# A change to a kernel

A Trainium2 kernel in raw Bass. Each change is traced through the code before it is run; then its result is given, and at the end why.

## The inputs

From the reference program:

~~~python
D_MODEL = 1024
BATCH = 1
SEQ = 512
DEPTH = 2
N_A_LAYERS = DEPTH // 2
N_B_LAYERS = DEPTH - N_A_LAYERS
CHUNK = 128
GMLP_WIDTH = 2 * D_MODEL
GMLP_GROUPS = 16
GMLP_GROUP_DIM = GMLP_WIDTH // GMLP_GROUPS
N_HEADS = 16
HEAD_DIM = D_MODEL // N_HEADS
Q_BLOCK = 128
FFN_HIDDEN = -(-8 * D_MODEL // (3 * 256)) * 256
EPS = 1e-6
DEPTH_2 = 1
D_PLE = 256
M_HEADS = 4
M_QK = 128
M_V = 256
M_WIDTH = M_HEADS * M_V
M_CHUNK = 64
CONV_W = 4
A_HEADS = 8
A_DH = 64
A_WIDTH = A_HEADS * A_DH
IDX_HEADS = 8
IDX_DH = 64
TOPK_MAX = 256
REL_BUCKETS = 32
REL_MAX_DIST = 128
D_MIX = M_WIDTH + A_WIDTH
PROJ_SIZES = [
    M_HEADS * M_QK,
    M_HEADS * M_QK,
    M_WIDTH,
    M_WIDTH,
    M_WIDTH,
    2 * M_HEADS,
    A_WIDTH,
    A_WIDTH,
    A_WIDTH,
    A_WIDTH,
    IDX_HEADS * IDX_DH,
    IDX_DH,
    IDX_HEADS,
]
PROJ_TOTAL = int(sum(PROJ_SIZES))
SPLIT_POINTS = [int(v) for v in np.cumsum(PROJ_SIZES)[:-1]]
_drawn_inputs = setup_inputs
def setup_inputs(seed=0):
    out = dict(first_inputs(seed))
    for name, value in second_inputs(seed + 1).items():
        if name != "x":
            out[name + "_2"] = value
    return out
def setup_inputs(seed=0):
    import zlib
    import numpy as np
    out = dict(_drawn_inputs(seed))
    spreads = {}
    factors = {'pre_mix_g': 2.991,
     'post_ffn_g': 2.735,
     'a_b_in': 8.0,
     'a_ln_g': 8.0,
     'a_ln_b': 48.082,
     'kv_ada_b': 7.92,
     'kv_norm_g': 3.852,
     'k_norm_g': 8.0,
     'b_q_norm_g': 6.575,
     'rel_bias_2': 3.218,
     'm_norm_2': 3.551}
    for name, (base, spread) in spreads.items():
        noise = np.random.default_rng([zlib.crc32(name.encode()), seed]).standard_normal(out[name].shape)
        drawn = base * np.exp(spread * noise) if base else spread * noise
        out[name] = __import__('jax').numpy.asarray(drawn.astype(out[name].dtype))
    for name, factor in factors.items():
        out[name] = (out[name] * factor).astype(out[name].dtype)
    return out
~~~

## The kernel

This version passes the check below. Parts that the changes do not touch are left out, as marked.

~~~python
from contextlib import ExitStack
import numpy as np
import concourse.bass as bass
from concourse import mybir
from concourse.alu_op_type import AluOpType as ALU
F32 = mybir.dt.float32
F32R = mybir.dt.float32r
ACT = mybir.ActivationFunctionType
ds = bass.ds
P = 128
T = 512
NB = T // P
D = 1024
# ... lines 14 to 18 left out
NH, DH = 16, 64
MH, MQK, MV = 4, 128, 256
AH = 8
# ... lines 22 to 27 left out
COLS = 256
KU = 4
RING = 4
REL_BUCKETS, REL_MAX_DIST = 32, 128
ADA_PE = 2
ADA_SETUP = 8
# ... lines 34 to 39 left out
V_PART = 4
TAIL = 4
UROW = 640
REL_COPIES = 32
O_MQ, O_MV, O_MO, O_MZ = 0, 1024, 2048, 3072
O_IF, O_AQ, O_AV, O_AZ, O_IXQ, O_IXK, O_IXW = 4096, 4104, 5128, 5640, 6152, 6664, 6728
def distance_buckets():
# ... lines 47 to 49 left out
    scale = np.float32(np.log(REL_MAX_DIST / exact))
# ... lines 51 to 53 left out
class Stage:
    def __init__(self, name, iters, kchunks, reader, token_major=False, second=None, wide=False):
# ... lines 56 to 62 left out
        self.groups = 2 * iters
STAGES = [
# ... lines 65 to 67 left out
    Stage("gate", 2, DC, "act"), Stage("fox_out", 1, DC, "dve", True, wide=True),
    Stage("gu1", 11, DC, "dve"), Stage("down1", 1, FC, "dve", True, wide=True),
    Stage("ixq", 1, DC, "act"), Stage("mqk", 2, DC, "act"), Stage("mv", 2, DC, "act", True),
    Stage("aqk", 2, DC, "act"), Stage("av", 1, DC, "act", True),
# ... lines 72 to 74 left out
def number_stages():
    unit = group = 0
    count = {"act": 0, "dve": 0}
    for s in STAGES:
        s.unit0, s.group0, s.read0 = unit, group, count[s.reader]
        unit += s.per_body * s.iters
        group += s.groups
        count[s.reader] += s.groups
        assert group % 2 == 0
    return {s.name: s for s in STAGES}
def build_program(nc, io):
    S = number_stages()
    ctx = ExitStack()
    with ctx:
        def sem(name):
            return ctx.enter_context(nc.semaphore(name))
        base = 16512
        cursor = [base]
        def place(name, shape, dt=F32, at=None):
            size = int(np.prod(shape[1:])) * 4
            if at is None:
                at = cursor[0]
                cursor[0] += (size + 31) // 32 * 32
            return nc.alloc_sbuf_tensor_at(name, shape, dt, offset=at)
        K = 1024
# ... lines 100 to 131 left out
        sq_at = cursor[0]
# ... lines 133 to 142 left out
        rel = place("rel", [REL_BUCKETS, AH])
        best = place("best", [P, 8])
        spacer = place("spacer", [P, 8])
        negmax = place("negmax", [P, 2, NB])
# ... lines 147 to 149 left out
        ph = cursor[0]
# ... lines 151 to 166 left out
        rows = place("rows", [P, 3, P], at=ph + 80 * K)
        c_row = place("c_row", [DC, P], at=ph + 81 * K + K // 2)
        act_hi = place("act_hi", [P, FC, T], F32R, at=ph)
        act_lo = place("act_lo", [P, FC, T], F32R, at=ph + 44 * K)
        xs_down = place("xs_down", [P, NB, D], at=ph + 16 * K)
        k_fox = place("k_fox", [P, DC, T], at=ph)
        q_fox = place("q_fox", [P, DC, T], at=ph + 16 * K)
        v_fox = place("v_fox", [P, NB, D], at=ph + 32 * K)
        gate = place("gate", [P, DC, T], at=ph + 48 * K)
# ... lines 176 to 182 stand in the diff
        gl_f = place("gl_f", [16, 5, T], at=ph + 83 * K)
        wf_raw = place("wf_raw", [P, DC, P], at=ph + 68 * K)
        wf_lo = place("wf_lo", [P, DC, P], F32R, at=ph + 68 * K)
        wf_hi = place("wf_hi", [P, DC, P], F32R, at=ph + 72 * K)
        og_hi = place("og_hi", [P, DC, T], F32R, at=ph)
        og_lo = place("og_lo", [P, DC, T], F32R, at=ph + 16 * K)
        xs_fox = place("xs_fox", [P, NB, D], at=ph + 48 * K)
        x_kept = place("x_kept", [P, DC, T], at=ph + 48 * K)
        mq = place("mq", [P, MH, T], at=ph)
# ... lines 192 to 196 left out
        aq = place("aq", [P, 4, T], at=ph + 50 * K)
        ak = place("ak", [P, 4, T], at=ph + 58 * K)
        av = place("av", [P, NB, AH * 64], at=ph + 66 * K)
# ... lines 200 to 202 left out
        p_in = place("p_in", [P, NB, DPLE], at=ph + 82 * K)
        XW, X_IF, X_FG, X_IW = 2 * P, P, P + 32, P + 64
        xw_raw = place("xw_raw", [P, DC, XW], at=ph)
        xw_lo = place("xw_lo", [P, DC, XW], F32R, at=ph)
        xw_hi = place("xw_hi", [P, DC, XW], F32R, at=ph + 87 * K)
        xpad = place("xpad", [P, 2, 516], at=ph + 87 * K + 4608)
        m_e = place("m_e", [P, 1280], at=ph + 92 * K)
        m_s = place("m_s", [P, 2, 1280], at=h_at + 5 * K + K // 2)
        hm = place("hm", [P, NB, MH * MV], at=h_at + 16 * K)
# ... lines 212 to 218 stand in the diff
        mix_lo = place("mix_lo", [P, 12, T], F32R, at=ph + 50 * K)
        pt_hi = place("pt_hi", [P, 2, T], F32R, at=ph + 24 * K)
        pt_lo = place("pt_lo", [P, 2, T], F32R, at=ph + 28 * K)
        row_u = place("row_u", [AH, UROW], at=ph + 92 * K)
        one_hot = place("one_hot", [REL_BUCKETS, UROW], at=ph + 44 * K)
        acc = ctx.enter_context(nc.psum_tensor("acc", [P, 2, 2, T], F32))
        ms = ctx.enter_context(nc.psum_tensor("ms", [P, T], F32))
        ada_ps = ctx.enter_context(nc.psum_tensor("ada_ps", [P, T], F32))
        aux = ctx.enter_context(nc.psum_tensor("aux", [P, 2, T], F32))
# ... lines 228 to 231 left out
        acc_read = {"act": sem("acc_read_act"), "dve": sem("acc_read_dve")}
# ... lines 233 to 253 left out
        kq_ready, sw_zero, sw_split_hi, sw_split, f_ps, f_read = (sem(n) for n in (
            "kq_ready", "sw_zero", "sw_split_hi", "sw_split", "f_ps", "f_read"))
# ... lines 256 to 260 left out
            "xpad_zero", "xpad_ready", "conv_ready", "conv_used", "u_ps"))
        y_ps = sem("y_ps")
        row_u_ready, dmask_ready, mz_ready, ogate_ready, fg_ready, em_ready = (sem(n) for n in (
            "row_u_ready", "dmask_ready", "mz_ready", "ogate_ready", "fg_ready", "em_ready"))
        mt_ps, mt_ready, mk_scaled, gb_ps, gb_ready, qk_ps = (sem(n) for n in (
            "mt_ps", "mt_ready", "mk_scaled", "gb_ps", "gb_ready", "qk_ps"))
        m_e_ready, m_s_ready, num_ps, r_ready, hm_sq, hm_ready = (sem(n) for n in (
            "m_e_ready", "m_s_ready", "num_ps", "r_ready", "hm_sq", "hm_ready"))
        mix_t, p_t, bdiag_ready, gain_ps, out_ready, hm_std, hm_scaled, diag_ready, ada_first_ps, v_norm_act, ln_ready, gain_ready = (sem(n) for n in (
# ... lines 270 to 279 stand in the diff
                for i in range(first, n):
                    body(i)
            else:
                with eng.Fori(first, n) as i:
                    body(i)
        def unit_no(st, i, j, x):
            return st.unit0 + i * st.per_body + (len(st.units[0]) if j else 0) + x
        def slot_of(st, i, j, x):
# ... lines 288 to 300 left out
        def columns(w, c0, step):
            def src(i, j, k0, nk, dst):
                c = c0 + step * 2 * i + step * j
                return [(dst, w[k0 * P:(k0 + nk) * P, ds(c, COLS)].rearrange("(k p) n -> p k n", p=P))]
            return src
        src_of = {}
        def gu_src(w):
            wv = w.rearrange("(k p) (a f) -> p k a f", p=P, a=2)
            def src(i, j, k0, nk, dst):
                f0 = 256 * i + 128 * j
                return [(dst.rearrange("p k (a f) -> p k a f", a=2)[:, :, a, :], wv[:, k0:k0 + nk, a, ds(f0, P)])
# ... lines 312 to 320 left out
        src_of["q"], src_of["gate"] = columns(io["b_w_qg"][0], 0, COLS), columns(io["b_w_qg"][0], D, COLS)
        src_of["fox_out"] = half_columns(io["b_w_o"][0])
        for name, c0 in (("ixq", O_IXQ), ("mqk", O_MQ), ("mv", O_MV), ("aqk", O_AQ), ("av", O_AV), ("mo", O_MO),
# ... lines 324 to 326 left out
        def ple_src(i, j, k0, nk, dst):
            w = io["w_ple"][0] if j else io["w_ple_gate"][0]
            return [(dst, w[k0 * P:(k0 + nk) * P, ds(256 * i, COLS)].rearrange("(k p) n -> p k n", p=P))]
# ... lines 330 to 353 left out
        def load_group(sp, name, i, j):
            st = S[name]
            for x in range(len(st.units[j])):
                load_unit(sp, st, src_of[name], i, j, x)
        def load_stage(sp, name, ada=None, unroll=False, skip=0):
            st = S[name]
# ... lines 360 to 368 left out
            first = (skip + 1) // 2
            if unroll or st.iters - first <= 1 or st.per_body % RING:
                for i in range(first, st.iters):
                    body(i)
            else:
                with sp.Fori(first, st.iters) as i:
# ... lines 375 to 379 left out
        def bank(b):
            return acc[:, b // 2, b % 2, :]
        OUT_BANKS = [[bank(0), bank(1), bank(2), bank(3)], [aux[:, 0, :], aux[:, 1, :], ms[:], ada_ps[:]]]
        GAIN_BANKS = [(aux[:, 0, :], aux[:, 1, :])] * 2 + [(ms[:], ada_ps[:]), (aux[:, 0, :], aux[:, 1, :])]
        XB_BANKS = [(bank(0), aux[:, 0, :]), (bank(1), aux[:, 1, :]), (aux[:, 0, :], aux[:, 1, :]), (ms[:], ada_ps[:])]
        XT_BANKS = [ms[:], aux[:, 0, :], aux[:, 1, :], bank(2), bank(3)]
        M_BANKS = [aux[:, 0, :], aux[:, 1, :], ada_ps[:], bank(3)]
        def qk_part(s):
            at, width = (0, 1, 2, 1)[s], P * (NB - s)
            return bank(at)[:, T - width:T] if s == NB - 1 else bank(at)[:, 0:width]
        XG_BANKS = [ms[:], ada_ps[:]]
        WIDTH = [P * (b + 1) for b in range(NB)]
# ... lines 392 to 404 stand in the diff
                for e in range(2):
                    sp.wait_ge(a["mb_ready"], 2 * i + e + 1)
                    for rows, ap in source(2 * i + e):
                        sp.dma_start(a["rb"][rows, e, :], ap).then_inc(a["rb_in"][e], 16)
            times(sp, a["pairs"], body, unroll=a["toeplitz"])
        def attention_pool(pool, a):
            pool.nop().then_inc(a["mb_ready"], 2)
            def body(i):
# ... lines 413 to 419 stand in the diff
                        lo = (NB - 1 - b) * P if a["toeplitz"] else 0
# ... lines 421 to 493 stand in the diff
                            last = pe.transpose(out[:, c:c + P], a["p"][:, e, OFF[b] + s * P:OFF[b] + (s + 1) * P], ident[:])
                            c += P
                    last.then_inc(a["t_ps"], 1)
            def values(h):
                pe.wait_ge(a["pt_act"], h + 2)
                pe.wait_ge(a["pt_dve"], 2 * h + 4)
                pe.wait_ge(a["o_read"], h + 2)
# ... lines 501 to 536 stand in the diff
                for n, s in ((0, 0), (2, 2)):
                    dve.wait_ge(a["t_ps"], 3 * h + 7 + n)
                    dve.tensor_copy(a["pT"][:, PT_OFF[s]:PT_OFF[s] + TW[s]], T_BANKS[n][0][:, 0:TW[s]]).then_inc(a["pt_dve"], 1)
                dve.reciprocal(rowinv[:, e, :], rowsum[:, e, :]).then_inc(a["sum_read"], 1)
                dve.drain()
            def outputs(h, e):
                dve.wait_ge(a["o_ps"], h + 2)
# ... lines 544 to 557 stand in the diff
                outputs(n - 1, 1)
            attention_loop(dve, a, first, step, last)
        def lead(eng, name, split, epilogue, following, unroll=False, started=False):
            st = S[name]
            def body(i):
                if not (started and isinstance(i, int) and i == 0):
                    split(eng, st, i, 1)
                epilogue(st, i, 0)
                split(eng, st, i + 1, 0)
                epilogue(st, i, 1)
            first = 1 if started and st.iters > 1 else 0
            if first:
                body(0)
            times(eng, st.iters - 1, body, unroll or st.per_body % RING != 0, first)
# ... lines 572 to 574 left out
            if following:
                split(eng, S[following], 0, 0, slice(0, 2) if S[following].wide else slice(None))
            epilogue(st, st.iters - 1, 1)
        def lead_ple(eng, split, epilogue):
            st = S["ple"]
# ... lines 580 to 585 left out
        def split_hi(act, st, i, j, units=slice(None)):
            for x, (_, nk) in list(enumerate(st.units[j]))[units]:
                s = slot_of(st, i, j, x)
                act.wait_ge(landed[s], landed_value(st, i, j, x))
                part = slice(0, KU if st.wide else nk)
                act.activation(w_hi[:, s, part, :], raw[:, s, part, :], ACT.Copy).then_inc(w_split_hi, 1)
        def split_lo(eng, st, i, j, units=slice(None)):
            for x, (_, nk) in list(enumerate(st.units[j]))[units]:
                s = slot_of(st, i, j, x)
                eng.wait_ge(w_split_hi, unit_no(st, i, j, x) + 1)
                part = slice(0, KU if st.wide else nk)
                eng.tensor_tensor(w_lo[:, s, part, :], raw[:, s, part, :], w_hi[:, s, part, :].bitcast(F32),
                                  ALU.subtract).then_inc(w_split, 1)
        def tokens_of(b):
            return slice(b * P, (b + 1) * P)
        def block_chunk(c):
            return tmp[:, c % 4, :].rearrange("p (k n) -> p k n", k=4)
        def feature_home(b, c, half):
            return XB_BANKS[b][half] if b else tmp[:, c % 4, :]
# ... lines 605 to 611 left out
        def _(sp):
# ... lines 613 to 646 left out
            def load_out(name, slots):
                st = S[name]
# ... lines 649 to 658 left out
            sp.dma_start(wf_raw[:, :, 0:NH], io["kv_w"][:, 2 * D:2 * D + NH].rearrange("(k p) n -> p k n", p=P)).then_inc(wf_in, 16)
            for name in ("v", "q", "gate"):
# ... lines 661 to 665 left out
            attention_sp(sp, fx, lambda h: [(slice(0, P), io["fox_nd"][ds(h, 1), :].broadcast_to([P, T]))])
# ... lines 667 to 674 left out
            for name in ("mqk", "mv", "aqk", "av", "mo"):
                load_stage(sp, name)
            sp.wait_ge(row_u_ready, 1)
            for h in range(AH):
# ... lines 679 to 683 left out
            sp.wait_ge(rel_u_out, 16 * AH)
# ... lines 685 to 690 left out
            sp.wait_ge(dx["lg_ready"], 4 * AH + 8)
# ... lines 692 to 700 left out
        def _(act):
            act.nop().then_inc(acc_read["act"], 2)
# ... lines 703 to 709 left out
            act.activation(c_act[:], aux[:, 0, 0:DC], ACT.Silu).then_inc(c_ok, 1)
# ... lines 711 to 725 left out
            def first_squares(n, st):
                wait_sums(act, st, 0, 0)
                for b in range(NB):
                    act.activation(junk[:, 0:T], OUT_BANKS[0][b], ACT.Square, accum_out=square_sum[:, 0, b:b + 1])
                    act.drain()
                    act.nop().then_inc(sq_ready, 1)
            def output_block(n, st, b):
# ... lines 733 to 738 left out
                act.nop().then_inc(sq_ready, 1)
# ... lines 740 to 742 left out
            def residual_block(n, b):
                act.wait_ge(x_ready, NB * n + b + 1)
                block_squares(b)
                act.activation(small[:, b:b + 1], square_sum[:, 4, b:b + 1], ACT.Sqrt, bias=eps[:], scale=1.0 / D).then_inc(xstd_ready, 1)
            def feature_block(name, b, col, shift, keep):
# ... lines 748 to 754 left out
                for k in range(4):
                    f = 4 + k
                    act.activation(feature_home(b, c, 1)[:, k * P:(k + 1) * P], src[:, k * P:(k + 1) * P], ACT.Identity if shift is not None else ACT.Copy,
                                   bias=shift[:, f:f + 1] if shift is not None else 0.0, scale=col[:, f:f + 1])
# ... lines 759 to 764 left out
            def scaled_block(n, b, dst):
                act.wait_ge(xinv_ready, NB // 2 * n + b - 1)
                act.activation(dst[:, b, :], x_tok[:, b, :], ACT.Copy, scale=small[:, 4 + b:5 + b]).then_inc(xn_act, 1)
# ... lines 768 to 792 left out
            def squares_of_group(src, g):
                for b in range(NB):
                    act.activation(junk[:, b * COLS:(b + 1) * COLS], src[:, b, :], ACT.Square, accum_out=square_sum[:, g, b:b + 1])
                    if b % 2:
                        act.drain()
                        act.nop().then_inc(sq_ready, 1)
            def deviation(n):
                act.wait_ge(sum_ready, n + 1)
                act.activation(small[:, 0:NB], square_sum[:, 4, :], ACT.Sqrt, bias=eps[:], scale=1.0 / D).then_inc(std_ready, 1)
            def hi_chunks(name, n, hi, k0=0, free=None):
                for k in range(k0, k0 + n):
# ... lines 804 to 807 left out
                    act.activation(hi[:, k, :], tmp[:, c % 4, :], ACT.Copy).then_inc(h_hi, 1)
# ... lines 809 to 811 left out
            act.activation(small[:, 0:NB], square_sum[:, 4, :], ACT.Sqrt, bias=eps[:], scale=1.0 / D).then_inc(std_ready, 1)
            for k in range(DC):
                act.wait_ge(xt_ps, k + 1)
                act.activation(x_first[:, k, :], XT_BANKS[k % len(XT_BANKS)], ACT.Copy).then_inc(kept_ready, 1)
            split_hi(act, S["mlp_u"], 0, 0)
            hi_chunks("h0", DC, hh)
            def epi_u(st, i, j):
                wait_sums(act, st, i, j)
                for m in range(2):
                    col = 4 * i + 2 * j + m
                    ins = act.activation(u[:, ds(col, 1), :], sums(j)[:, m:m + 1, :], ACT.Gelu_apprx_tanh,
                                         bias=par_b[:, ds(88 + col, 1)])
                ins.then_inc(acc_read["act"], 1)
            lead(act, "mlp_u", split_hi, epi_u, "mlp_v")
            def epi_v(st, i, j):
                act.wait_ge(v_added, 2 * i + j + 1)
                part = v[:, :, ds(COLS * (2 * i + j), COLS)]
                act.activation(part, part, ACT.Gelu_apprx_tanh).then_inc(v_gelu, 1)
# ... lines 830 to 832 left out
            act.activation(small[:, 0:NB], moments[:, :, 1], ACT.Sqrt, bias=eps[:]).then_inc(ln_std, 1)
            act.wait_ge(ln_ready, 1)
            for g in range(0, GC, V_PART):
                for b in range(NB // 2, NB):
                    part = v[:, b, g * P:(g + V_PART) * P]
                    act.activation(part, part, ACT.Identity, bias=ln_shift[:, b:b + 1], scale=small[:, 4 + b:5 + b]).then_inc(v_norm_act, 1)
# ... lines 839 to 842 left out
            def gu_epilogue(st, i, j):
                wait_sums(act, st, i, j)
                act.wait_ge(acc_read["dve"], st.read0 + 2 * i + j + 1)
# ... lines 846 to 848 left out
            def head_norm_epilogue(dst, c0):
                def epi(st, i, j):
# ... lines 851 to 857 left out
                    act.activation(dst[:, t:t + 2, :], sums(j), ACT.Copy).then_inc(acc_read["act"], 1)
# ... lines 859 to 861 left out
            def head_deviation(c):
                for m in range(2):
# ... lines 864 to 866 left out
                    act.activation(tmp[:, m, :], aux[:, m, :], ACT.Sqrt, bias=eps[:], scale=1.0 / DH).then_inc(hstd, 1)
            lead(act, "k", split_hi, head_norm_epilogue(k_fox, 0), "v", unroll=True, started=True)
            act.wait_ge(wf_in, 16)
            act.activation(wf_hi[:], wf_raw[:], ACT.Copy).then_inc(sw_split_hi, 1)
            def tokens_epilogue(dst):
                def epi(st, i, j):
                    wait_sums(act, st, i, j)
                    c = COLS * (2 * i + j)
                    act.activation(dst[:, :, c:c + COLS], sums_tok(j), ACT.Copy).then_inc(acc_read["act"], 1)
                return epi
            def log_sigmoid(ab, n):
# ... lines 878 to 880 left out
                act.activation(ab, ab, ACT.Ln, bias=1.0).then_inc(ls_log, 1)
# ... lines 882 to 890 left out
            def func_epilogue(dst, func):
                def epi(st, i, j):
                    wait_sums(act, st, i, j)
                    t = 4 * i + 2 * j
                    act.activation(dst[:, t:t + 2, :], sums(j), func).then_inc(acc_read["act"], 1)
# ... lines 896 to 908 left out
            def scaled_epilogue(dst, scale):
                def epi(st, i, j):
                    wait_sums(act, st, i, j)
                    t = 4 * i + 2 * j
                    act.activation(dst[:, t:t + 2, :], sums(j), ACT.Copy, scale=scale).then_inc(acc_read["act"], 1)
                return epi
            def ixq_epilogue(st, i, j):
                scaled_epilogue(ixq, 64.0 ** -0.5)(st, i, j)
                if j == 0:
                    act.wait_ge(xw_in, 16 * 5)
                    act.activation(xw_hi[:], xw_raw[:], ACT.Copy).then_inc(sw_split_hi, 1)
            lead(act, "ixq", split_hi, ixq_epilogue, "mqk", unroll=True, started=True)
            def conv_epilogue(st, i, j):
                for n in range(IX_STEP * (2 * i + j), IX_STEP * (2 * i + j + 1)):
# ... lines 923 to 926 left out
                    act.activation(tmp[:, n % 2, 0:w], aux[:, n % 2, 0:w], ACT.Relu).then_inc(ix_relu, 1)
# ... lines 928 to 933 left out
                act.activation(xpad[:, :, 3:3 + T], sums(j), ACT.Copy).then_inc(acc_read["act"], 1)
# ... lines 935 to 940 left out
            def mv_epilogue(st, i, j):
                wait_sums(act, st, i, j)
                act.activation(mv[:, :, 2 * i + j, 0:MV], sums_tok(j), ACT.Copy).then_inc(acc_read["act"], 1)
            lead(act, "mv", split_hi, mv_epilogue, "aqk", unroll=True)
            act.activation(mk[:], mk[:], ACT.Copy, scale=MQK ** -0.5).then_inc(mk_scaled, 1)
            def aqk_epilogue(st, i, j):
# ... lines 947 to 949 left out
                act.activation(dst, sums(j), ACT.Copy, scale=64.0 ** -0.5 if t < 4 else 1.0).then_inc(acc_read["act"], 1)
# ... lines 951 to 957 left out
            act.activation(gate_row[0:MH, :], gate_row[0:MH, :], ACT.Exp, scale=-1.0).then_inc(em_ready, 1)
            def mz_epilogue(st, i, j):
# ... lines 960 to 963 left out
                act.activation(tmp[:, 2:4, :], sums(j), ACT.Silu).then_inc(acc_read["act"], 1)
                act.drain().then_inc(mz_ready, 1)
            lead(act, "mz", split_hi, mz_epilogue, "az", unroll=True)
            act.nop().then_inc(m_e_ready, 1)
            act.nop().then_inc(hm_sq, 1)
            def decays(h):
                act.wait_ge(gb_ready, h + 2)
                act.wait_ge(m_s_ready, h + 1)
                for s in range(NB):
                    bias = mt[:, 0, s, ds(h, 1)]
# ... lines 974 to 977 left out
            act.wait_ge(rel_u_out, 16 * AH)
            decays(0)
            lead(act, "az", split_hi, func_epilogue(az, ACT.Silu), "mix_out", unroll=True)
            def head_squares(h):
# ... lines 982 to 987 left out
                act.nop().then_inc(hm_sq, 1)
# ... lines 989 to 994 left out
            act.activation(m_stat[:, 3], m_stat[:, 2], ACT.Sqrt, bias=eps[:], scale=1.0 / MV).then_inc(hm_std, 1)
# ... lines 996 to 1005 left out
            def ple_epilogue(st, i, j):
                if j == 0:
# ... lines 1008 to 1010 left out
                    act.wait_ge(acc_read["dve"], st.read0 + 2 * i + 2)
# ... lines 1012 to 1020 left out
        def _(pool):
# ... lines 1022 to 1051 left out
            def lo_block(name, b):
                for half in range(2):
                    c = CH[name] + 2 * b + half
                    part = slice(4 * half, 4 * half + 4)
                    pool.wait_ge(h_hi, c + 1)
                    pool.tensor_tensor(hl[:, part, tokens_of(b)], block_chunk(c), hh[:, part, tokens_of(b)].bitcast(F32), ALU.subtract).then_inc(h_ready, 1)
# ... lines 1058 to 1079 left out
            pool.nop().then_inc(act_ready, 2)
# ... lines 1081 to 1106 left out
            pool.wait_ge(w_used, S["ixq"].unit0 + RING)
# ... lines 1108 to 1135 left out
        def _(pe):
            pe.nop().then_inc(w_used, RING)
# ... lines 1138 to 1141 left out
            def gemm(name, hi, lo, ready, ready0, after=None, unroll=False, second=None, before_chunk=None, n=None):
                st = S[name]
                before = STAGES[STAGES.index(st) - 1] if st.group0 else None
                def body(i):
                    for j in range(2):
                        pe.wait_ge(acc_read[st.reader], st.read0 + 2 * i + j + 1)
                        if before and before.reader != st.reader:
                            pe.wait_ge(acc_read[before.reader], before.read0 + before.groups + j + 1)
# ... lines 1150 to 1186 left out
            def first_pair(st, before, hi, lo, ready, ready0, after, before_chunk, n):
                for half in range(2):
                    tokens = slice(2 * P * half, 2 * P * (half + 1))
                    for j in range(2):
                        if half == 0:
                            pe.wait_ge(acc_read[st.reader], st.read0 + j + 1)
                            if before.reader != st.reader:
                                pe.wait_ge(acc_read[before.reader], before.read0 + before.groups + j + 1)
                        pe.wait_ge(ready, ready0 + 4 + 4 * half)
# ... lines 1196 to 1214 left out
            def gemm_out(n, name, hi, lo, ready, ready0, before_chunk=None, free=(), apart=False):
# ... lines 1216 to 1229 left out
                def acc_free(j):
                    pe.wait_ge(acc_read[st.reader], st.read0 + j + 1)
                    if before.reader != st.reader:
                        pe.wait_ge(acc_read[before.reader], before.read0 + before.groups + j + 1)
# ... lines 1234 to 1252 left out
                for s, value in free:
                    pe.wait_ge(s, value)
# ... lines 1255 to 1285 left out
            def ada_column(step, par):
                pe.wait_ge(ada_ready, step - ADA_PAIRS + 1)
                column_sums(ada_ps[:, 2 * par:2 * par + 2], ada_acc[:, par, :]).then_inc(ada_sum, 1)
# ... lines 1289 to 1320 left out
            pe.transpose(aux[:, 0, 0:DC], c_row[:], ident[0:DC, 0:DC]).then_inc(c_ps, 1)
# ... lines 1322 to 1329 left out
            for n, r in enumerate((112, 104, 74)):
                pe.transpose(bank(1 + n)[:, 0:r], rows[0:r, n, :], ident[0:r, 0:r]).then_inc(par_t, 1)
# ... lines 1332 to 1394 left out
            def head_squares(c):
                for t in (c, c + 1):
# ... lines 1397 to 1399 left out
                    pe.matmul(aux[:, t % 2, :], head_ones[:], sq[:, t % 2, :], start=True, stop=True).then_inc(hs_ps, 1)
# ... lines 1401 to 1409 left out
            def forget_gates(i, j):
                if (i, j) == (0, 0):
                    head_squares(6)
                if (i, j) == (1, 0):
# ... lines 1414 to 1418 left out
                    ins.then_inc(f_ps, 1)
# ... lines 1420 to 1428 left out
            def to_features(src, k, done_sem, chunk, first):
# ... lines 1430 to 1434 left out
            pe.wait_ge(fx["o_read"], NH + 2)
# ... lines 1436 to 1450 left out
            def indexer_beside(i, j, k):
# ... lines 1452 to 1457 left out
                if (i, j, k) == (0, 0, DC - IX_CHUNKS):
                    pe.wait_ge(acc_read["act"], S["mqk"].read0 + 2)
                per_chunk = IX_STEP // IX_CHUNKS
                n0 = IX_STEP * (2 * i + j) + per_chunk * (k - (DC - IX_CHUNKS))
                for n in range(n0, n0 + per_chunk if k >= DC - IX_CHUNKS else n0):
                    b, h = 1 + n // IH, n % IH
                    half = slice(64 * (h % 2), 64 * (h % 2) + 64)
# ... lines 1465 to 1473 left out
            pe.matmul(aux[0:AH, 1, 0:UROW - T], rel[:], one_hot[:, T:UROW], start=True, stop=True).then_inc(u_ps, 1)
# ... lines 1475 to 1479 left out
            pe.nop().then_inc(qk_ps, 1)
            pe.nop().then_inc(num_ps, 1)
# ... lines 1482 to 1487 left out
            ins.then_inc(mt_ps, 1)
            pe.wait_ge(mt_ready, 1)
            def head_gates(h):
                pe.wait_ge(gb_ready, h + 1)
                pe.matmul(ms[:], sel[:, h, :], inv_diag[0:MH].rearrange("p b t -> p (b t)"), start=True, stop=True).then_inc(gb_ps, 1)
            head_gates(0)
            gemm("az", hh, hl, h_ready, CH["h4"], unroll=True)
            pe.wait_ge(acc_read["act"], S["az"].read0 + S["az"].groups + 2)
            def head_products(h):
                pe.wait_ge(m_s_ready, h + 1)
# ... lines 1498 to 1501 left out
            def head_values(h, e):
                pe.wait_ge(m_s_ready, h + 2)
# ... lines 1504 to 1522 left out
            pe.wait_ge(dx["o_read"], AH + 2)
# ... lines 1524 to 1534 left out
            def x_chunks(i, j):
                g = 2 * i + j
                for k in range(max(2 * g - 2, 0), 2 * g + (2 if g == S["mix_out"].groups - 1 else 0)):
                    pe.wait_ge(acc_read["dve"], S["mix_out"].read0 + k // 2 + 3)
# ... lines 1539 to 1552 left out
        def _(dve):
# ... lines 1554 to 1571 left out
            def wide_finish(q):
                dve.wait_ge(ada_sum, ADA_SETUP - ADA_PAIRS + q + 1)
                cols = slice(2 * ADA_SETUP + DC * q, 2 * ADA_SETUP + DC * (q + 1))
# ... lines 1575 to 1636 left out
            def output_tail(n, name, dst, col, shift=None, keep=False):
                def update(b):
                    r = small[:, 4 + b:5 + b]
                    dve.wait_ge(sq_ready, 8 * n + 4 + b + 1)
                    dve.tensor_tensor(OUT_BANKS[1][b], OUT_BANKS[1][b], gain_row[:, T:D], ALU.mult)
                    dve.wait_ge(std_ready, 1 + NB * n + b + 1)
                    dve.reciprocal(r, small[:, b:b + 1])
                    dve.drain()
                    for g in range(2):
                        part = x_tok[:, b, g * T:(g + 1) * T]
                        ins = dve.scalar_tensor_tensor(part, OUT_BANKS[g][b], r, part, ALU.mult, ALU.add)
                    ins.then_inc(x_ready, 1)
                    if b % 2:
                        dve.drain().then_inc(acc_read["dve"], 1)
                def scale(b):
# ... lines 1652 to 1673 left out
                def low_part(b):
                    for half in range(2):
                        c = CH[name] + 2 * b + half
                        part = slice(4 * half, 4 * half + 4)
# ... lines 1678 to 1760 left out
            for g in range(0, GC, V_PART):
                for b in range(NB // 2):
                    part = v[:, b, g * P:(g + V_PART) * P]
# ... lines 1764 to 1861 left out
            def add_head(n):
                b, h = 1 + n // IH, n % IH
                part = score[:, OFF[b] - P:OFF[b] - P + WIDTH[b]]
# ... lines 1865 to 1891 left out
            for b in range(1, NB):
                part = score[:, OFF[b] - P:OFF[b] - P + WIDTH[b]]
# ... lines 1894 to 1966 left out
            def head_scales():
# ... lines 1968 to 1972 left out
                for b in range(NB):
                    part = hm[:, b, :].rearrange("p (h d) -> p h d", h=MH)
# ... lines 1975 to 1993 left out
            for g in range(st.groups):
                wait_sums(dve, st, g // 2, g % 2)
                part = x_tok[:, :, g * COLS:(g + 1) * COLS]
# ... lines 1997 to 2007 left out
            for i in range(st.iters):
# ... lines 2009 to 2014 left out
                part = x_tok[:, :, i * COLS:(i + 1) * COLS]
# ... lines 2016 to 2041 left out
~~~

## The check

Each version is built for the chip and then run in the instruction-level simulator with its race detector on. The run must end, and the outputs must be finite and agree with the reference within bounds. A version can fail by a data race, a semaphore race, a deadlock, NaN or inf, wrong values, a read of memory that it has not written, or a refusal by the build. The simulator fills memory that was never written with NaN and refuses most reads of bytes that still belong to an earlier tile.

## Change 1, to the kernel above

~~~diff
--- before.py
+++ after.py
@@ -176,7 +176,6 @@
         fx = {
             "rb": place("fox_rb", [P, 2, T], at=ph + 64 * K), "mb": place("fox_mb", [P, 2, 1280], at=ph + 68 * K),
             "mask": place("fox_mask", [P, 1280], at=ph + 78 * K),
-            "qz": place("fox_qz", [P, 2, T], at=ph + 94 * K),
             "o": place("fox_o", [P, NB, D], at=h_at),
             "p": place("fox_p", [P, 2, 1280], at=h_at + 16 * K), "pT": place("fox_pT", [P, 1280], at=h_at + 26 * K),
         }
@@ -212,7 +211,6 @@
         dx = {
             "rb": place("dsa_rb", [P, 2, T], at=gain_at), "mb": place("dsa_mb", [P, 2, 1280], at=ph + 87 * K),
             "p": place("dsa_p", [P, 2, 1280], at=ph + 16 * K), "pT": place("dsa_pT", [P, 1280], at=ph + 26 * K),
-            "qz": place("dsa_qz", [P, 2, T], at=sq_at),
             "o": place("dsa_o", [P, NB, AH * 64], at=h_at + 8 * K), "mask": dmask,
         }
         mix_hi = place("mix_hi", [P, 12, T], F32R, at=ph)
@@ -270,10 +268,11 @@
             "mix_t", "p_t", "bdiag_ready", "gain_ps", "out_ready", "hm_std", "hm_scaled", "diag_ready", "ada_first_ps", "v_norm_act", "ln_ready", "gain_ready"))
         for kind, a in (("fox", fx), ("dsa", dx)):
             a["rb_in"] = [sem(f"{kind}_rb_in{e}") for e in range(2)]
-            for n in ("mb_ready", "staged", "s_ps", "lg_ready", "e_ready", "t_ps", "pt_act", "pt_dve", "o_ps", "o_read", "sum_read", "zeroed"):
+            for n in ("mb_ready", "s_ps", "lg_ready", "e_ready", "t_ps", "pt_act", "pt_dve", "o_ps", "o_read", "sum_read"):
                 a[n] = sem(f"{kind}_{n}")
-        fx.update(q=q_fox, k=k_fox, v=v_fox, pairs=NH // 2, toeplitz=False, rb_dmas=1, qz_free=(f_ps, 1), mb_free=None)
-        dx.update(q=aq, k=ak, v=av, pairs=AH // 2, toeplitz=True, rb_dmas=P // REL_COPIES, qz_free=(mt_ps, 1), mb_free=(m_s_ready, MH + 1))
+        fx.update(q=q_fox, k=k_fox, v=v_fox, pairs=NH // 2, toeplitz=False, rb_dmas=1, mb_free=None,
+                  banks_free=((acc_read["act"], 2 + S["gate"].read0 + S["gate"].groups),))
+        dx.update(q=aq, k=ak, v=av, pairs=AH // 2, toeplitz=True, rb_dmas=P // REL_COPIES, banks_free=(), mb_free=(m_s_ready, MH + 1))
         block = ctx.enter_context(nc.Block())
         def times(eng, n, body, unroll=False, first=0):
             if n - first <= 1 or unroll:
@@ -392,13 +391,20 @@
         OFF = [sum(WIDTH[:b]) for b in range(NB)]
         TW = [P * (NB - s) for s in range(NB)]
         TOFF = [sum(TW[:s]) for s in range(NB)]
-        T_BANKS = [(aux[:, 0, :], (0,)), (aux[:, 1, :], (1, 3)), (ada_ps, (2,))]
+        T_BANKS = [(aux[:, 0, :], (0,)), (aux[:, 1, :], (1, 3)), (ms[:, T // 2:T], (2,))]
+        S_BANKS = [[bank(0)[:, 0:P], bank(2)[:, 0:T // 2], bank(0)[:, P:T], bank(1)],
+                   [bank(3)[:, 0:P], bank(2)[:, T // 2:T], bank(3)[:, P:T], ada_ps[:]]]
+        S_PARTS = [[(0, 0), (0, 1), (1, 0), (2, 1)], [(2, 0), (1, 1), (3, 0), (3, 1)]]
+        L_PARTS = [[(0, 0), (1, 0)], [(2, 0), (3, 0)], [(0, 1), (2, 1)], [(1, 1)], [(3, 1)]]
+        L_ORDER = [p for part in L_PARTS for p in part]
+        L_DONE = [4, 8]
+        S_FREE = {(0, 0): 3, (0, 1): 6, (1, 0): 7, (2, 1): 6, (2, 0): 9, (1, 1): 10, (3, 0): 4, (3, 1): 8}
+        S_READ = {(0, 0): 1, (1, 0): 3, (2, 0): 5, (3, 0): 7, (0, 1): 4, (2, 1): 4, (1, 1): 6, (3, 1): 8}
         PT_OFF = {0: 0, 1: T, 3: T + TW[1], 2: 2 * T}
         def attention_loop(eng, a, first, step, last):
             first()
             with eng.Fori(1, a["pairs"]) as i:
-                step(i, 0)
-                step(i, 1)
+                step(i)
             last(2 * a["pairs"])
         def attention_sp(sp, a, source):
             def body(i):
@@ -413,7 +419,7 @@
                 for e in range(2):
                     h = 2 * i + e
                     pool.wait_ge(a["rb_in"][e], 16 * a["rb_dmas"] * (i + 1))
-                    pool.wait_ge(a["lg_ready"], 4 * h + 4)
+                    pool.wait_ge(a["lg_ready"], 8 * i + L_DONE[e])
                     if isinstance(h, int) and h == 1 and a["mb_free"]:
                         pool.wait_ge(*a["mb_free"])
                     for b in range(NB):
@@ -421,73 +427,60 @@
                         last = pool.tensor_tensor(a["mb"][:, e, OFF[b]:OFF[b] + WIDTH[b]], a["rb"][:, e, lo:lo + WIDTH[b]],
                                                   a["mask"][:, OFF[b]:OFF[b] + WIDTH[b]], ALU.add)
                     last.then_inc(a["mb_ready"], 1)
-            pool.wait_ge(*a["qz_free"])
-            pool.drain()
-            pool.memset(a["qz"][64:P, 0, :], 0.0)
-            pool.memset(a["qz"][0:64, 1, :], 0.0).then_inc(a["zeroed"], 1)
-            pool.drain()
             body(0)
             with pool.Fori(1, a["pairs"]) as i:
                 body(i)
         def attention_act(act, a):
             act.nop().then_inc(a["pt_act"], 1)
-            def stage(i):
-                act.wait_ge(a["s_ps"], 8 * i + 1)
-                for e in range(2):
-                    half = slice(64 * e, 64 * e + 64)
-                    act.activation(a["qz"][half, e, :].unsqueeze(1), a["q"][half, ds(i, 1), :], ACT.Copy).then_inc(a["staged"], 1)
-            def exps(h, e):
-                act.wait_ge(a["sum_read"], h + 1)
-                for b in range(NB):
-                    act.wait_ge(a["lg_ready"], 4 * h + b + 9)
-                    part = a["p"][:, e, OFF[b]:OFF[b] + WIDTH[b]]
-                    act.activation(part, part, ACT.Exp, bias=negmax[:, e, b:b + 1], scale=-1.0,
+            def exps(i, part):
+                for b, e in L_PARTS[part]:
+                    n = L_ORDER.index((b, e))
+                    if b == 0:
+                        act.wait_ge(a["sum_read"], 2 * i + e + 1)
+                    act.wait_ge(a["lg_ready"], 8 * i + n + 9)
+                    cols = a["p"][:, e, OFF[b]:OFF[b] + WIDTH[b]]
+                    act.activation(cols, cols, ACT.Exp, bias=negmax[:, e, b:b + 1], scale=-1.0,
                                    accum_out=rowsum[:, e, b:b + 1]).then_inc(a["e_ready"], 1)
             def copy(h):
                 act.wait_ge(a["o_ps"], h + 1)
                 act.wait_ge(a["t_ps"], 3 * h + 8)
                 act.activation(a["pT"][:, T:2 * T], T_BANKS[1][0], ACT.Copy).then_inc(a["pt_act"], 1)
             def first():
-                stage(0)
-                exps(0, 0)
-                stage(1)
-                exps(1, 1)
+                for part in range(3):
+                    exps(0, part)
                 copy(0)
-            def step(i, e):
-                h = 2 * i + e
-                if e:
-                    stage(i + 1)
-                exps(h, e)
-                copy(h - 1)
-            first()
-            with act.Fori(1, a["pairs"] - 1) as i:
-                step(i, 0)
-                step(i, 1)
-            n = 2 * a["pairs"]
-            exps(n - 2, 0)
-            copy(n - 3)
-            exps(n - 1, 1)
-            copy(n - 2)
-            copy(n - 1)
+                exps(0, 3)
+                exps(0, 4)
+            def step(i):
+                exps(i, 0)
+                copy(2 * i - 1)
+                exps(i, 1)
+                exps(i, 2)
+                copy(2 * i)
+                exps(i, 3)
+                exps(i, 4)
+            def last(n):
+                copy(n - 1)
+            attention_loop(act, a, first, step, last)
         def attention_pe(pe, a):
             pe.nop().then_inc(a["t_ps"], 6)
-            pe.nop().then_inc(a["s_ps"], 1)
             pe.nop().then_inc(a["o_ps"], 1)
-            def scores(i, e):
-                h = 2 * i + e
-                pe.wait_ge(a["staged"], 2 * i + e + 1)
-                for b in range(NB):
-                    pe.wait_ge(a["lg_ready"], 4 * h + b + 5)
-                    pe.matmul(bank(b)[:, 0:WIDTH[b]], a["qz"][:, e, b * P:(b + 1) * P],
-                              a["k"][:, ds(i, 1), 0:WIDTH[b]].rearrange("p a t -> p (a t)"),
+            def scores(i, part):
+                for b, e in S_PARTS[part]:
+                    rows = slice(64 * e, 64 * e + 64)
+                    pe.wait_ge(a["lg_ready"], 8 * i + S_FREE[b, e])
+                    pe.matmul(S_BANKS[e][b], a["q"][rows, i, b * P:(b + 1) * P], a["k"][rows, i, 0:WIDTH[b]],
                               start=True, stop=True).then_inc(a["s_ps"], 1)
-            def transposes(h, e):
-                pe.wait_ge(a["e_ready"], 4 * h + 4)
+            def transposes(h):
+                e = h % 2
+                pe.wait_ge(a["e_ready"], 8 * (h // 2) + L_DONE[e])
                 for n, (out, blocks) in enumerate(T_BANKS):
                     if n == 1:
                         pe.wait_ge(a["pt_act"], h + 1)
                     else:
                         pe.wait_ge(a["pt_dve"], 2 * h + 1 + n // 2)
+                    if n == 2:
+                        pe.wait_ge(a["o_read"], h + 2)
                     c = 0
                     for s in blocks:
                         for b in range(s, NB):
@@ -501,36 +494,40 @@
                 for b in range(NB):
                     for s in range(b + 1):
                         c = PT_OFF[s] + (b - s) * P
-                        last = pe.matmul(ms[:, b * 64:b * 64 + 64], a["pT"][:, c:c + P], a["v"][:, s, ds(h * 64, 64)],
+                        last = pe.matmul(ms[:, b * 64:b * 64 + 64], a["pT"][:, c:c + P], a["v"][:, s, h * 64:h * 64 + 64],
                                          start=s == 0, stop=s == b)
                 last.then_inc(a["o_ps"], 1)
-            def first():
-                pe.wait_ge(a["zeroed"], 1)
-                scores(0, 0)
-                scores(0, 1)
-                transposes(0, 0)
-            def step(i, e):
-                scores(i, e)
-                values(2 * i + e - 2)
-                transposes(2 * i + e - 1, 1 - e)
-            def last(n):
-                values(n - 2)
-                transposes(n - 1, 1)
-                values(n - 1)
-            attention_loop(pe, a, first, step, last)
+            for s, value in a["banks_free"]:
+                pe.wait_ge(s, value)
+            scores(0, 0)
+            scores(0, 1)
+            transposes(0)
+            for i in range(1, a["pairs"]):
+                scores(i, 0)
+                values(2 * i - 2)
+                transposes(2 * i - 1)
+                scores(i, 1)
+                values(2 * i - 1)
+                transposes(2 * i)
+            n = 2 * a["pairs"]
+            values(n - 2)
+            transposes(n - 1)
+            values(n - 1)
         def attention_dve(dve, a):
             dve.nop().then_inc(a["lg_ready"], 8)
             dve.nop().then_inc(a["pt_dve"], 2)
             dve.nop().then_inc(a["o_read"], 2)
             dve.nop().then_inc(a["sum_read"], 2)
-            def soft(h, e):
-                dve.wait_ge(a["mb_ready"], h + 3)
-                dve.wait_ge(a["t_ps"], 3 * h + 3)
-                for b in range(NB):
-                    dve.wait_ge(a["s_ps"], 4 * h + b + 2)
+            def soft(i, part):
+                for b, e in L_PARTS[part]:
+                    h = 2 * i + e
+                    if b == 0:
+                        dve.wait_ge(a["mb_ready"], h + 3)
+                        dve.wait_ge(a["t_ps"], 3 * h + 3)
+                    dve.wait_ge(a["s_ps"], 8 * i + S_READ[b, e])
                     dve.memset(spacer[:, 4 * e + b:4 * e + b + 1], 0.0)
-                    part = slice(OFF[b], OFF[b] + WIDTH[b])
-                    dve.tensor_tensor_reduce(a["p"][:, e, part], bank(b)[:, 0:WIDTH[b]], a["mb"][:, e, part], -1.0, 3e38,
+                    cols = slice(OFF[b], OFF[b] + WIDTH[b])
+                    dve.tensor_tensor_reduce(a["p"][:, e, cols], S_BANKS[e][b], a["mb"][:, e, cols], -1.0, 3e38,
                                              ALU.add, ALU.min, negmax[:, e, b:b + 1]).then_inc(a["lg_ready"], 1)
             def copies(h, e):
                 dve.wait_ge(a["o_ps"], h + 1)
@@ -544,14 +541,20 @@
                 dve.tensor_tensor(a["o"][:, :, ds(h * 64, 64)], ms[:, 0:NB * 64].rearrange("p (b d) -> p b d", b=NB),
                                   rowinv[:, e, :].unsqueeze(2).broadcast_to([P, NB, 64]), ALU.mult).then_inc(a["o_read"], 1)
             def first():
-                soft(0, 0)
-                soft(1, 1)
+                for part in range(4):
+                    soft(0, part)
                 copies(0, 0)
-            def step(i, e):
-                h = 2 * i + e
-                soft(h, e)
-                outputs(h - 2, e)
-                copies(h - 1, 1 - e)
+                soft(0, 4)
+            def step(i):
+                soft(i, 0)
+                outputs(2 * i - 2, 0)
+                copies(2 * i - 1, 1)
+                soft(i, 1)
+                soft(i, 2)
+                outputs(2 * i - 1, 1)
+                soft(i, 3)
+                copies(2 * i, 0)
+                soft(i, 4)
             def last(n):
                 outputs(n - 2, 0)
                 copies(n - 1, 1)
~~~

### Trace

1. Hunks in order.
- `fox_qz` and `dsa_qz` go.
- Semaphores `staged` and `zeroed` and the `qz_free` pairs go. `banks_free` arrives: one `acc_read["act"]` wait for fox, empty for dsa.
- `T_BANKS[2]` moves from `ada_ps` to `ms[:, 256:512]`. Tables `S_BANKS`, `S_PARTS`, `L_PARTS`, `S_FREE`, `S_READ` and `L_DONE` arrive, and the loop step now covers a head pair.
- Pool waits on `8 * i + L_DONE[e]`. The qz memsets, two drains and a wait go.
- ACT loses `stage`; `exps` goes by part.
- PE reads `q` and `k` on 64 partitions, is unrolled, and transposes wait on `o_read`.
- DVE `soft` goes by part, and `first`/`step` are reordered.

2. Shapes. `S_BANKS[e][b]` widths are 128, 256, 384 and 512, equal to `WIDTH`. Bank 0 holds (0,0) at 0:128 and (2,0) at 128:512. Bank 2 holds (1,0) and (1,1), bank 3 holds (0,1) and (2,1), bank 1 holds (3,0), and `ada_ps` holds (3,1). Each output is inside one 2 KiB bank. Operands `a["q"][rows, i, ...]` are [64,128] and `a["k"][rows, i, ...]` are [64,width], both starting at partition 0 or 64, which are legal row tiles. Formerly the other 64 rows met zeros in `qz`, so the product is the same.

3. Are the `lg_ready` numbers right? DVE starts with 8, then (0,0) gives 8i+9, (1,0) 10, (2,0) 11, (3,0) 12, (0,1) 13, (2,1) 14, (1,1) 15, (3,1) 16. The previous trip's values are 8 less.
- (0,0) waits 8i+3: previous (2,0) read from bank 0.
- (0,1) and (2,1) wait 6: previous (2,1) read, and (0,1) before it.
- (1,0) waits 7: previous (1,1) read.
- (2,0) waits 9 and (1,1) waits 10: this trip's bank neighbours read.
- (3,0) waits 4 and (3,1) waits 8.
Every reuse is covered.

4. Can DVE read a bank while PE writes its other half? PE counts (0,0)=1, (0,1)=2, (1,0)=3, (2,1)=4, (2,0)=5, (1,1)=6, (3,0)=7, (3,1)=8. `S_READ` gives (0,1) the value 4, so its read starts after (2,1) has landed in the same bank 3. Banks 0 and 2 are guarded the other way by 9 and 10. No PE/DVE overlap remains.

5. Row tiles. The Trainium skill's PSUM page says two TensorE writes from different row tiles of one tiling mode into one bank and quadrant collide. Banks 0 and 1 see only rows 0:64 among scores, and bank 3 and `ada_ps` only rows 64:128. Bank 2 sees both, but (1,1) waits for the DVE read of (1,0), and (1,0) of the next trip for the read of (1,1). Closed.

6. `ms` is shared by values (0:256) and block 2 transposes (256:512). Transposes of h wait `o_read >= h + 2`; with 2 initial, that is `outputs(h-1)` done. `values(h)` waits `pt_dve >= 2*h + 4`, so the copy out of `ms[:, 256:512]` is done. `outputs(h)` waits `o_ps >= h + 2`, and the next write of `ms` waits for it. A clear of written-bits between these falls on finished groups. Closed.

7. Softmax buffers. `exps` for b 0 waits `sum_read >= h+1`, i.e. `copies(h-2)`. `soft` for b 0 waits `t_ps >= 3h+3`, transposes(h-2) complete, which covers `p` and `negmax` order. Transposes(h) wait `e_ready >= 8*(h//2)+4` or +8: four and eight increments in `L_ORDER`. Pool waits 8i+4 for e=0 and 8i+8 for e=1, when the former half of `mb` has been read. Closed.

8. Deadlock, first trip. PE (0,0), (0,1), (1,0), (2,1) pass on 8. DVE reads (0,0) and (1,0) to 10. PE issues the rest. DVE runs parts 1 to 3, ACT exps 0 to 2, e_ready reaches 4, transposes(0) run, ACT copy(0) and DVE copies(0,0) follow, then (3,1).
Trip i=1: PE scores(1,0) need lg 11, 14, 15, 14, all reached by soft(0,3). values(0) needs pt_act 2 and pt_dve 4. transposes(1) need e_ready 8, then o_read 3 from outputs(0), which DVE issues after soft(1,0), itself needing only s_ps 9 and 11 and t_ps 9. ACT copy(1) follows exps(1,0). PE scores(1,1) need lg 17, 18. values(1) needs copy(1) and copies(1,1). DVE outputs(1,1) precedes copies(2,0), and transposes(2) need o_read 4 from it. No cycle.

9. Middle and last trips. For fox i=4, transposes(8) wait e_ready 36 = 4*8+4, after ACT parts 0 and 1. The last trip i=7 leaves values(14), transposes(15), values(15). ACT `last` gives copy(15), after copy(14) in the loop. DVE gives outputs(14), copies(15), outputs(15). The outside wait `dx["lg_ready"], 4 * AH + 8` is 40, and four pairs give 8+32 = 40. `fx["o_read"]` NH+2 = 18 is also met.

10. Removed waits on Pool. `f_ps` also kept Pool from `fox_mb` (68K to 78K), which overlies `wf_hi` and `wf_lo`. Is that still ordered? Pool waits `rb_in` for a row of `io["fox_nd"]`, the gate data computed from the products that `f_ps` announces, so the data chain implies it, although its store is left out. For dsa, `mb` half 1 over `m_e` keeps `mb_free`. Half 0 (87K to 92K) touches the tail of `xpad`; its rb load follows SP's `row_u_ready` and `rel_u_out`, and `row_u` itself overlies `xpad`. The lines that order `row_u` after the convolution are left out.

11. Removed waits on PE. `staged` also told PE that ACT had finished earlier work. For fox accumulators, `banks_free` replaces it: `2 + read0 + groups` is the last gate read. (3,1) into `ada_ps` follows lg 10, so DVE's earlier reads are past. An earlier ACT read of `ada_ps` is not visible.

12. Does PE know that `q` is complete? For dsa, `aq` is written by ACT with `.then_inc(acc_read["act"], 1)`, and PE waits for `S["az"].read0 + S["az"].groups + 2` earlier. Closed. For fox, `q_fox` goes through head normalisation with `kq_ready`; who waits for it is left out. PE already read `k_fox` directly, but `q` is finished later. This stays open.

13. dsa with `banks_free=()`: banks 0 to 2 were last used by `qk_part`, and `head_values` waits `m_s_ready >= h + 2`, which suggests their reads are done. Bank 3 and `ada_ps` are in `M_BANKS`. `ada_ps` is past lg 10, but bank 3 is written by (0,1) with no visible wait for the last numerator read; lines 1504 to 1522 are left out. Also open.

14. Weighing. Every count in the new tables agrees, no cycle appears, and the row tile rule is kept. The riskiest new access is PE's direct read of `q_fox`, together with bank 3 in dsa; the printed lines show no fault there, and `banks_free` closes the fox accumulators. A pass is forecast, with a data race as the main alternative.

Verdict before the run: it passes the check (chance of passing: 75 in 100).

### Result

The version passed the check. It also gave the right result on a Trainium2 chip.

## Why change 1 passed

A near version failed with a data race:

~~~text
PsumBankConflict: PSUM bank conflict (core 0): DVE READ(ms) and the earlier PE WRITE(ms) both use PSUM bank 4, partitions 0-31, and nothing orders them: the earlier instruction is PE instruction #4708 and engine DVE is only synchronized with PE instructions through #4698.
Prior Instruction I-9594 :  PE Matmult out=[dt.float32@ms_set+384:[[512, 128], [1, 128]]] in=[dt.float32@ident_55_set:[[128, 128], [1, 128]], dt.float32@fox_p_121_set+1024:[[2560, 128], [1, 128]]] start_tensor_calc=True stop_tensor_calc=True is_transpose=True tile_size=(128, 128) tile_position=(0, 0)  update:S[fox_t_ps]++1
[cut]
~~~

From that version to this one (the hunks that bear on the fault; 6 others are left out):

~~~diff
--- before.py
+++ after.py
@@ -476,5 +481,5 @@
                         pe.wait_ge(a["pt_dve"], 2 * h + 1 + n // 2)
                     if n == 2:
-                        pe.wait_ge(a["o_read"], h + 1)
+                        pe.wait_ge(a["o_read"], h + 2)
                     c = 0
                     for s in blocks:
~~~

Block 2 transposes now write `ms[:, T // 2:T]`, in the same PSUM bank as the 256 value columns that DVE `outputs` reads. Disjoint columns do not help: the Trainium skill's PSUM page says two engines collide on one bank and 32-partition quadrant at any address, and the message reports bank 4, partitions 0-31.

The line that keeps this right is `pe.wait_ge(a["o_read"], h + 2)`. `o_read` starts at 2 and `outputs(h-1)` raises it to h+2, so block 2 of transposes(h) starts only after that read.

The near version waited for `h + 1`, which `outputs(h-2)` already meets. PE could then issue values(h-1) and the transposes of h, while `outputs(h-1)` waits only for `o_ps` from values(h-1). The message fits: a PE transpose from `ident` and `fox_p` into `ms_set+384`, a DVE READ(ms), nothing ordering them.

In the other direction, `pe.wait_ge(a["pt_dve"], 2 * h + 4)` ends the DVE copy out of `ms[:, 256:512]` before values(h) writes the bank.

The score banks hold too: `S_FREE` and `S_READ` keep every DVE read apart from the PE writes into the same bank, and bank 2, the only score bank with both row tiles, has a DVE read between them.

The six other hunks of the near diff are not printed; whether they were needed was not run.

The trace in hindsight. The forecast was right. Step 6 decided it: it derived that `o_read >= h + 2` means `outputs(h-1)` is done, the ordering whose lack the message reports. Steps 3, 4 and 5 close the score banks, and their counts recompute.

Step 10 is false in "touches the tail of `xpad`": `xpad` runs from ph + 91.5K to about ph + 95.5K, so half 0 of `dsa_mb` (87K to 92K) covers its first 512 bytes. Step 8 is false in "needing only s_ps 9 and 11 and t_ps 9": `soft(1, 0)` also waits for `mb_ready` 5, which Pool gives after `lg_ready` 12 and its `rb_in` wait, so no cycle follows.

Steps 10 to 13 leaned partly on left-out lines: `row_u` after the convolution, earlier ACT reads of `ada_ps`, completion of `q_fox`, and bank 3 before dsa. The pass with the race detector on settles these for the simulator; the chip run gave the right result.

To carry over. When a PSUM tile moves into a bank that another engine reads at other columns, count the wait to the last reader of the whole bank, and work out which iteration the semaphore's initial credit makes it mean.
